# A change to a kernel

A Trainium2 kernel in raw Bass. Each change is traced through the code before it is run; then its result is given, and at the end why.

## The inputs

From the reference program:

~~~python
D_MODEL = 1024
BATCH = 1
SEQ = 256
DEPTH = 2
H_A = 8
DH_A = 128
D_CQ = 256
ROT_A = DH_A // 4
H_IDX = 8
D_IDX = 64
ROT_IDX = D_IDX // 4
TOPK_MAX = 256
Q_BLOCK = 128
ROPE_THETA = 500000.0
MAX_POS_OFFSET = 1024
N_R = 64
H_R = D_MODEL // N_R
D_R = H_R * N_R
LORA_W = 64
LORA_A = 64
LORA_V = 32
LORA_G = 128
GN_EPS = 64e-5
D_FF = ((8 * D_MODEL // 3 + 127) // 128) * 128
CONV_W = 3
LN_EPS = 1e-5
ATT_SIZES = (D_CQ, DH_A, DH_A, D_IDX, H_IDX)
RWKV_SIZES = (D_R, D_R, D_R, LORA_W, LORA_A, LORA_G)
N_ATT = sum(ATT_SIZES)
N_GATE = 2 * D_MODEL
N_RWKV = sum(RWKV_SIZES)
N_IN0 = N_ATT + N_GATE + N_RWKV
N_IN = N_IN0 + LORA_V
kernel_name = 'hybrid_dsa_rwkv7_deepnorm_trunk'
~~~

The reference program's inputs, by name, type and shape:

~~~text
x: float32 [1, 256, 1024]
positions: int32 [1, 256]
w_in0: float32 [1024, 5960]
w_in_rest: float32 [1, 1024, 5992]
b_gate: float32 [2, 2048]
g_cq: float32 [2, 256]
w_uq: float32 [2, 256, 1024]
w_iq: float32 [2, 256, 512]
g_ik: float32 [2, 64]
b_ik: float32 [2, 64]
w_oa: float32 [2, 1024, 1024]
mu_rwkv: float32 [2, 3328]
mu_vres: float32 [1, 32]
w0: float32 [2, 1024]
w2: float32 [2, 64, 1024]
a0: float32 [2, 1024]
a2: float32 [2, 64, 1024]
v0: float32 [1, 1024]
v2: float32 [1, 32, 1024]
g2: float32 [2, 128, 1024]
k_k: float32 [2, 1024]
k_a: float32 [2, 1024]
r_k: float32 [2, 16, 64]
g_lnx: float32 [2, 1024]
b_lnx: float32 [2, 1024]
w_ob: float32 [2, 1024, 1024]
w_out: float32 [2, 1024, 1024]
ln1_g: float32 [2, 1024]
ln1_b: float32 [2, 1024]
w_up: float32 [2, 1024, 5632]
conv_w: float32 [2, 3, 2816]
conv_b: float32 [2, 2816]
w_down: float32 [2, 2816, 1024]
ln2_g: float32 [2, 1024]
ln2_b: float32 [2, 1024]
~~~

## The kernel

This version passes the check below. Parts that the changes do not touch are left out, as marked.

~~~python
import math
from contextlib import ExitStack
import numpy as np
import concourse.bass as bass
from concourse import mybir
F32 = mybir.dt.float32
F32R = mybir.dt.float32r
I32 = mybir.dt.int32
U32 = mybir.dt.uint32
ALU = mybir.AluOpType
ACT = mybir.ActivationFunctionType
AX = mybir.AxisListType.X
P = 128
D = 1024
T = 256
DEPTH = 2
# ... lines 17 to 35 left out
CH = 64
NCH = T // CH
GROUPS = 4
GB = KB // GROUPS
NU = GB * NCH
NEG = -1e30
TAKEN = -3e38
# ... lines 43 to 55 stand in the diff
    return [-GAPS] * FIRST_MIDS + [GAPS * g + gap_of(g, i) for g in range(GROUPS)
                                   for i in range(1, 4 * len(round_pairs(g)), 2)]
def round_pairs(g):
    if g + 1 == GROUPS:
        return gates_of(g) + [("oa", i) for i in range(OA_EARLY)]
    return [("rkv", 3 * (g + 1) + t) for t in RKV_ORDER] + gates_of(g)
def gates_of(g):
    start = GATES_FIRST + sum(GATES_CHUNKS[:g])
    return [("gate", i) for i in range(start, start + GATES_CHUNKS[g])]
def pairs_done(g, lev=None, c=None):
# ... lines 66 to 85 left out
def scores_order(layer):
    k0, k1, v0, v1 = rkv_slots(0)[2:]
    fill = [("vres", 0)] * (layer > 0) + [k0, k1, v0]
# ... lines 89 to 115 left out
LEVELS = 6
BLOCKED = 3
HB = CH // 2
class Steps:
    def __init__(self, sem, names):
        self.sem, self.names, self.value, self.next = sem, names, {}, 0
        for r, steps in enumerate(names):
            for name in steps:
                self.value[r, name] = len(self.value) + 1
    def __call__(self, r, name):
        return self.sem, self.value[r, name]
    def inc(self, r, name):
        self.next += 1
        assert self.value[r, name] == self.next, (r, name, self.value[r, name], self.next)
        return self.sem, 1
def trunk(nc, x_in, pos_in, stream, lora_in, cpar_in, rpar_in, const_in, masks_in, out, x_dram, v_dram):
    ctx = ExitStack()
    with ctx:
        def sb(name, shape, dt=F32):
            return ctx.enter_context(nc.sbuf_tensor(name, shape, dt))
# ... lines 136 to 141 left out
        def sem(name):
            return ctx.enter_context(nc.semaphore(name))
        ps = ctx.enter_context(nc.psum_tensor("ps", [P, 8, 512], F32))
        def bank(n):
            return ps[:, n, :]
        def units(n):
# ... lines 148 to 153 stand in the diff
        def step64(n):
            return ps[:, n, 0:GB * CH].rearrange("p (b s) -> p b s", s=CH)
        def tok(n):
            return ps[:, n, :].rearrange("p (b t) -> p b t", t=T)
# ... lines 158 to 184 left out
        lg = scratch[:, 0:768]
# ... lines 186 to 195 left out
        tha, kkn = tha_kkn[:, 0, :, :], tha_kkn[:, 1, :, :]
        dA, dB, tmp = sb("dA", [P, GB, T]), sb("dB", [P, GB, T]), sb("tmp", [P, GB, T])
# ... lines 198 to 207 left out
        ak, rk = ak_rk[:, :, 0, :], ak_rk[:, :, 1, :]
        W, bt = W_bt[:, 0, :, :], W_bt[:, 1, :, :]
        kt, Vc = kt_V[:, 0, :, :], kt_V[:, 1, :, :]
        X, Y = X_Y[:, 0, :, :], X_Y[:, 1, :, :]
# ... lines 212 to 214 left out
        akV = sq
        Zs, Qs, S = sb("Zs", [P, GB, CH]), sb("Qs", [P, GB, CH]), sb("S", [P, 2, GB, CH])
        Sa = sb("Sa", [P, GB, CH])
        diag = [t[:, :, :].rearrange("p a b -> p (a b)") for t in (Zs, Qs)]
        ktV = sb("ktV", [P, (NCH - 1) * GB, CH])
        pend = sb("pend", [P, 2, GB, NCH])
        yt = sb("yt", [P, NU, CH])
# ... lines 222 to 268 left out
        def q64(h):
            return slice(64 * h, 64 * h + 64)
        def block_rows(h, i):
            return slice(64 * h + HB * i, 64 * h + HB * i + HB)
        def block_cols(i):
            return slice(HB * i, HB * i + HB)
        HEADS = (q64(0), q64(1))
        OTHER = (q64(1), q64(0))
        R = DEPTH * GROUPS
# ... lines 278 to 324 left out
        dve_dense = Steps(sem("dve_dense"), [sum([[n] if n[0] in shifted + ("oa", "ob") else
# ... lines 326 to 329 left out
        def by_layer(name, steps):
            return Steps(sem(name), [steps] * DEPTH)
        def by_round(name, steps):
            return Steps(sem(name), [steps] * R)
# ... lines 334 to 355 left out
        dve_x = Steps(sem("dve_x"), [[f"mix{i}" for i in range(4)] + [w + n for w in "AB" for n in norm_steps(l, w)]
# ... lines 357 to 359 left out
        act_lora = Steps(sem("act_lora"), [[f"w{i}" for i in lora_blocks(l)] + ["tanh"] + [f"x{i}" for i in lora_blocks(l)]
                                           for l in L2])
        dve_lora = Steps(sem("dve_lora"), [["w0", "x0", "x1", "w1"] + ["w2", "x2"] * (l > 0) for l in L2])
# ... lines 363 to 365 left out
        act_att = Steps(sem("act_att"), [["p", "ssq", "cqT", "kT", "qi", "qiT"]
# ... lines 367 to 371 left out
        dve_att = Steps(sem("dve_att"), [["wi", "kst", "kmv"] + rope("rk") + ["cq", "kic", "ki"] + rope("rki") + rope("rqi")
# ... lines 373 to 375 left out
                                         + sum([[f"causal{t}"] + sum([[f"max{t}{i}", f"rep{t}{i}"] for i in range(8)], [])
                                                + [f"sel{t}", f"selb{t}", f"keep{t}"] for t in range(TT)], [])
                                         + sum([[f"lh{g}", f"lg{g}", f"mx{g}", f"rc{g}", f"pn{g}"] for g in range(GROUPS)], [])
                                         for l in L2])
        pool_att = by_layer("pool_att", ["eps", "rs"])
        pe_prep = Steps(sem("pe_prep"), [(["ss", "zw", "za"] if r % GROUPS else ["zw", "za", "ss"]) + (["zv"] if r >= GROUPS else []) + ["rnT", "rnx"]
                                         for r in range(R)])
        act_prep = Steps(sem("act_prep"), [["kk2", "thw", "tha", "P", "Pp", "iP", "kt"]
                                           + (["thv"] if r >= GROUPS else []) for r in range(R)])
        dve_prep = Steps(sem("dve_prep"), [(["ss"] if r % GROUPS else []) + ["s", "cum", "cp"]
                                           + (["rnT", "pend"] if r % GROUPS else ["pend", "ss", "rnT"]) + [ "kkn", "k2", "kb", "arc", "bneg", "kp"]
# ... lines 387 to 404 stand in the diff
                           + sum([[f"Z{c}", f"T{c}"][0:2 if c < NCH - 1 else 1] * (c > 0) + [f"S{c}a", f"S{c}"] * (c < NCH - 1)
                                  for c in range(NCH)], []))
        dve_y = by_round("dve_y", ["y", "m", "m2", "yc", "v8", "yr", "yb1", "yb"])
        pool_y = by_round("pool_y", ["rstd"])
        block = ctx.enter_context(nc.Block())
        @block.sync
        def _(sp):
# ... lines 412 to 421 left out
            def refill(n, k, wait, value):
                sp.wait_ge(wait, value)
                src = stream[n] if isinstance(n, int) else stream[bass.ds(n, 1)].rearrange("a p d -> p (a d)")
                sp.dma_start(ring[:, k, :], src).then_inc(landed[k], 16)
# ... lines 426 to 438 left out
            while n < len(SLOTS):
# ... lines 440 to 445 left out
                wait = dve_split.sem if split else slot_used
# ... lines 447 to 462 left out
        def _(pool):
            def small_rows(l):
                if l:
                    pool.wait_ge(*pe_bonus(GROUPS * l - 1, "zg"))
                    pool.wait_ge(*pe_prep(GROUPS * l - 1, "za"))
# ... lines 468 to 519 left out
        def _(pe):
# ... lines 521 to 577 left out
            def turned_half(l, w, t):
# ... lines 579 to 585 left out
                for i in range(4):
                    for b in range(2):
                        dst = tok(banks[i])[:, b, t * P:t * P + P]
                        src = x_tok[:, t, (2 * i + b) * P:(2 * i + b + 1) * P]
                        if w == "T" and l == 0:
                            mm = pe.transpose(dst, src, ident)
                        else:
                            mm = pe.matmul(dst, src, diag[t], start=True, stop=True)
                    if w == "T":
                        mm.then_inc(*pe_x.inc(l, f"T{t}{i}"))
                    elif t:
                        mm.then_inc(*pe_x.inc(l, f"U{i}"))
            def prep_1(r):
                l, g = divmod(r, GROUPS)
                if g == 0:
                    pe.wait_ge(*dve_lora(l, "w0"))
                    pe.wait_ge(*dve_lora(l, "x0"))
                    pe.wait_ge(*act_att(l, "qT"))
                else:
                    pe.wait_ge(*act_att(l, f"o{g - 1}"))
                for b in range(GB):
                    c = slice((GB * g + b) * P, (GB * g + b) * P + P)
                    for n, (w, x) in enumerate(((lw_hi[0][:, c], lx_hi[:, 0, :]), (lw_hi[0][:, c], lx_lo[:, 0, :]),
                                                (lw_lo[:, 0, c], lx_hi[:, 0, :]))):
                        zw = pe.matmul(tok(6)[:, b, :], w[q64(0)], x[q64(0)], start=(n == 0), stop=(n == 2))
                        if b == GB - 1 and n == 2:
                            zw.then_inc(*pe_prep.inc(r, "zw"))
                        za = pe.matmul(tok(7)[:, b, :], w[q64(1)], x[q64(1)], start=(n == 0), stop=(n == 2))
                za.then_inc(*pe_prep.inc(r, "za"))
            def prep_v(r):
                l, g = divmod(r, GROUPS)
                if l:
                    pe.wait_ge(*dve_lora(l, "x2"))
                    pe.wait_ge(*act_prep(r, "thw"))
                    for b in range(GB):
                        c = (GB * g + b) * P
                        mm = pe.matmul(tok(6)[:, b, :], lw_hi[2][0:96, c:c + P], lx_hi[0:96, 2, :], start=True, stop=True)
                    mm.then_inc(*pe_prep.inc(r, "zv"))
            def prep_ss(r):
                l, g = divmod(r, GROUPS)
# ... lines 626 to 632 stand in the diff
                        j = 2 * (TT * b + t)
                        mm = pe.matmul(bank(4)[:, j:j + 2], tmp[:, b, t * P:t * P + P], C["hsel"], start=True, stop=True)
                mm.then_inc(*pe_prep.inc(r, "ss"))
            def prep_rnT(r):
                pe.wait_ge(*pool_prep(r, "rn"))
                pe.transpose(bank(4)[0:8, 128:256], rn[:, :], ident).then_inc(*pe_prep.inc(r, "rnT"))
            def prep_rnx(r):
                pe.wait_ge(*dve_prep(r, "rnT"))
                for b in range(GB):
                    for t in range(TT):
                        j = TT * b + t
                        mm = pe.matmul(tok(4)[:, b, t * P:t * P + P], C["rowsel"][0:8, j * P:j * P + P], rnT[:, :],
                                       start=True, stop=True)
# ... lines 646 to 662 stand in the diff
                    mm = product(tok(7)[:, b, :], (lw_hi[1][:, c], lw_lo[:, 1, c]), (lx_hi[:, 1, :], lx_lo[:, 1, :]), True, True)
                mm.then_inc(*pe_bonus.inc(r, "zg"))
            def att_logits(l, g):
                r = GROUPS * l + g
                pe.wait_ge(*act_wkv(r, "tokB"))
# ... lines 668 to 671 left out
                mm.then_inc(*pe_att.inc(l, f"lg{g}"))
# ... lines 673 to 682 left out
            def att_values(l, g):
                pe.wait_ge(*act_att(l, f"pT{g}"))
# ... lines 685 to 695 left out
            def crossed(dst, left, right, u, start=True, stop=True):
                for q, o in zip(HEADS, OTHER):
                    mm = pe.matmul(dst[o], left[q, u, :], right[q], start=start, stop=stop)
                return mm
            def per_block(dst, left, right, u, right_of=block_cols):
                for i in range(2):
                    for h in range(2):
                        q = block_rows(h, i)
                        mm = pe.matmul(dst[q, 0:HB], left[q, u, block_cols(i)], right[q, u, right_of(i)], start=True, stop=True)
                return mm
            def across(dst, left, right, u, i, left_cols, right_cols):
                for h in range(2):
# ... lines 708 to 713 stand in the diff
                return mm
            def turned_unit(dst, src, u, to=HEADS):
                for q, o in zip(HEADS, to):
                    mm = pe.matmul(dst[o, u, :], src[q, u, :], ident[q, q], start=True, stop=True)
                return mm
            def turned(dst, src, to=HEADS):
                for u in range(NU):
                    mm = turned_unit(dst, src, u, to)
                return mm
            def wkv(r, fill):
                l, g = divmod(r, GROUPS)
                bc = lambda c: [NCH * b + c for b in range(GB)]
                fill(0)
                pe.wait_ge(*dve_prep(r, "bneg"))
# ... lines 728 to 734 stand in the diff
                pe.wait_ge(*dve_prep(r, "kp"))
                if g:
                    pe.wait_ge(*dve_y(r - 1, "y"))
                for u in range(NU):
                    gram_b = per_head(units(2)[:, u, :], b_of, rhs[:, u, :], u)
                    if u == NU - 1:
                        gram_b.then_inc(*pe_wkv.inc(r, "gramB"))
                    for q, o in zip(HEADS, OTHER):
                        gram_k = pe.matmul(units(4)[o, u, :], k_of[q, u, :], rhs[q, u, :], start=True, stop=True)
                gram_k.then_inc(*pe_wkv.inc(r, "gramK"))
                pe.wait_ge(*(dve_prep(r, "v") if l else dve_dense(l, ("rkv", 3 * g + 2))))
                for u in range(NU):
                    tok_v = turned_unit(unit64(6), by_unit(vs_own), u, OTHER)
                    if u == NU - 1:
                        tok_v.then_inc(*pe_wkv.inc(r, "V"))
                    tok_b = turned_unit(unit64(7), b_of, u)
                tok_b.then_inc(*pe_wkv.inc(r, "tokB"))
                for n in (1, 2, 3):
                    fill(n)
                pe.wait_ge(*dve_wkv(r, "nTrb"))
                for k in range(2):
                    for u in range(4 * k, 4 * k + 4):
                        w = per_head(half64("W", k)[:, u - 4 * k, :], nT, X[:, u, :], u)
                        if u == 4 * k + 3:
                            w.then_inc(*pe_wkv.inc(r, f"W1{k}"))
                        if u == 0:
                            pe.wait_ge(*dve_wkv(r, "akrk"))
                        side = turned_unit(unit64(5), k_of, u, OTHER)
                    if k == 0:
                        fill(4)
                side.then_inc(*pe_wkv.inc(r, "tokK"))
                pe.wait_ge(*act_wkv(r, "tokB"))
                for k in range(2):
                    pe.wait_ge(*act_wkv(r, f"W1{k}"))
                    for u in range(4 * k, 4 * k + 4):
                        xw = per_head(half64("XW", k)[:, u - 4 * k, :], Y, W[:, u, :], u)
                        if u == 4 * k + 3:
                            xw.then_inc(*pe_wkv.inc(r, f"XW1{k}"))
                        side = swapped(unit64(4)[:, u, :], ak[:, u, :], Vc[:, u, :])
                    if k == 0:
                        fill(5)
                side.then_inc(*pe_wkv.inc(r, "akV"))
                step_units = sum([bc(c) for c in range(NCH - 1)], [])
# ... lines 778 to 783 stand in the diff
                                w = per_head(dst, nT, X[:, u, :], u)
                            elif lev < LEVELS - 1:
                                w = per_block(dst, nT, X, u)
                            else:
# ... lines 788 to 801 stand in the diff
                        for u in range(4 * k, 4 * k + 4):
# ... lines 803 to 825 stand in the diff
                    s_old = S[:, (c + 1) % 2, :, :]
                    y = [unit64(5)[:, u, :] for u in bc(c)]
                    if c:
                        for b, u in enumerate(bc(c)):
                            mm = per_head(step64(2)[:, b, :], a_of, s_old[:, b, :], u)
                            if b == GB - 1:
                                mm.then_inc(*pe_wkv.inc(r, f"Z{c}"))
                            crossed(y[b], r_of, s_old[:, b, :], u, start=(b == 0), stop=False)
# ... lines 834 to 839 stand in the diff
                    if g + 1 < GROUPS and c == 0:
                        prep_v(r + 1)
                        prep_rnT(r + 1)
                    pe.wait_ge(*act_wkv(r, f"Q{c}"))
                    for b, u in enumerate(bc(c)):
                        if c < NCH - 1:
                            mm = per_head(step64(2)[:, b, :], bt, Qs[:, b, :], u)
                            if b == GB - 1:
                                mm.then_inc(*pe_wkv.inc(r, f"S{c}"))
                        mm = crossed(y[b], rb, Qs[:, b, :], u, start=(c == 0), stop=(c == 0 or b == GB - 1))
                    mm.then_inc(*pe_wkv.inc(r, f"y{c}"))
# ... lines 851 to 853 left out
            for l in L2:
# ... lines 855 to 911 left out
                def queries(j):
                    w = slot(l, "uq", j)
                    if j:
                        pe.wait_ge(*act_att(l, "kT"))
# ... lines 916 to 926 left out
                def scores_of(i):
                    pe.wait_ge(*act_att(l, "qiT" if i < 2 else f"s{i - 2}"))
# ... lines 929 to 959 left out
                r0 = GROUPS * l
                first = sum([pair_pieces(l, ("gate", i), xT) for i in range(GATES_FIRST)], [])
                for k, ps_ in enumerate(([], [prep_1], [prep_ss, prep_v], [prep_rnT], [prep_rnx])):
                    for p in ps_:
                        p(r0)
# ... lines 965 to 967 left out
                    piece()
                for g in range(GROUPS):
                    gaps = {n: [] for n in range(GAPS)}
# ... lines 971 to 979 stand in the diff
                    gaps[VALUES].append(lambda: att_values(l, g))
                    def fill(n):
                        for p in gaps[n]:
                            p()
                    wkv(r0 + g, fill)
# ... lines 985 to 987 left out
                y_back(r0 + GROUPS - 1)
# ... lines 989 to 1028 left out
        def _(act):
            def shift_scaled(l, n, dst, blocks):
                act.wait_ge(*pair_done(l, n))
                src = tok(pair_at[l, n] % 2)
# ... lines 1033 to 1053 left out
            def gate(l, i):
                act.wait_ge(*pair_done(l, ("gate", i)))
                src = tok(pair_at[l, ("gate", i)] % 2)
# ... lines 1057 to 1060 left out
            def xT_out(l):
                banks = x_banks(l, "T")
                for t in range(TT):
                    for i in (0, 2) if t else range(4):
                        act.wait_ge(*pe_x(l, f"T{t}{i}"))
                        dst, src = xT[:, 2 * i:2 * i + 2, t * P:t * P + P], tok(banks[i])[:, :, t * P:t * P + P]
# ... lines 1067 to 1090 left out
            def prep_kk(r):
                l, g = divmod(r, GROUPS)
                act.wait_ge(*dve_dense(l, ("rkv", 3 * g + 1)))
                if r:
                    act.wait_ge(*pe_bonus(r - 1, "bonus"))
                for b in range(GB):
                    last = act.activation(tmp[:, b, :], ks[:, b, :], ACT.Square, scale=cp(l, "k_k", GB * g + b))
                last.then_inc(*act_prep.inc(r, "kk2"))
            def prep_tanh(r, what, bias, dst, src):
                g = r % GROUPS
                act.wait_ge(*pe_prep(r, {"thw": "zw", "tha": "za", "thv": "zv"}[what]))
                for b in range(GB):
                    last = act.activation(dst[:, b, :], tok(src)[:, b, :], ACT.Tanh, scale=0.5, bias=dp(bias, GB * g + b))
                last.then_inc(*act_prep.inc(r, what))
            def prep_exp(r):
                g = r % GROUPS
                act.wait_ge(*dve_prep(r, "cp"))
                act.activation(flat(dA), flat(dB), ACT.Exp, scale=-DECAY).then_inc(*act_prep.inc(r, "P"))
                act.activation(flat(dC), flat(dC), ACT.Exp, scale=-DECAY).then_inc(*act_prep.inc(r, "Pp"))
                act.activation(flat(dB), flat(dB), ACT.Exp, scale=DECAY).then_inc(*act_prep.inc(r, "iP"))
                act.wait_ge(*pe_prep(r, "ss"))
                act.wait_ge(*act_prep(r, "tha"))
# ... lines 1113 to 1115 left out
                last.then_inc(*act_prep.inc(r, "kt"))
            def y_square(r):
                act.wait_ge(zeroed, 3)
                act.wait_ge(*dve_y(r, "yc"))
                act.activation(sq[:, :, :], yt[:, :, :], ACT.Square, scale=N_R ** -0.5, bias=half[:, 8:9]).then_inc(*act_y.inc(r, "sq"))
            def y_norm(r):
                l, g = divmod(r, GROUPS)
                act.wait_ge(*pe_yT(r, "yT"))
# ... lines 1124 to 1127 left out
                last.then_inc(*act_y.inc(r, "yn"))
            def att_exp(l, g):
# ... lines 1130 to 1134 left out
                last.then_inc(*act_att.inc(l, f"e{g}"))
            def att_pT(l, g):
                act.wait_ge(*pe_att(l, f"pT{g}"))
                act.copy(pT, ps[:, 6:8, 0:384]).then_inc(*act_att.inc(l, f"pT{g}"))
            def att_o(l, g):
                act.wait_ge(*pe_att(l, f"o{g}"))
                act.copy(oT[:, 2 * g:2 * g + 2, :], tok(6)).then_inc(*act_att.inc(l, f"o{g}"))
            def levels(r, lev):
                for k in range(2):
                    act.wait_ge(*pe_wkv(r, f"W{lev}{k}"))
                    n = CH if lev < BLOCKED else HB
                    act.copy(W[:, 4 * k:4 * k + 4, 0:n], half64("W", k)[:, :, 0:n]).then_inc(*act_wkv.inc(r, f"W{lev}{k}"))
                    if lev > 1:
                        mids_up_to(r // GROUPS, mids_by(GAPS * (r % GROUPS) + 1 + 2 * lev + k))
                if lev == 1:
                    act.wait_ge(*pe_wkv(r, "tokK"))
                    act.copy(kt, unit64(5)).then_inc(*act_wkv.inc(r, "tokK"))
                    if r % GROUPS:
                        y_square(r - 1)
                    mids_up_to(r // GROUPS, mids_by(GAPS * (r % GROUPS) + 4))
                    act.wait_ge(*pe_wkv(r, "akV"))
                    if r % GROUPS:
# ... lines 1157 to 1169 stand in the diff
                    act.wait_ge(v_saved, 16 * GROUPS)
                    act.dma_start(flat(vf), v_dram[0]).then_inc(v_back, 16)
                xT_out(l)
# ... lines 1173 to 1180 left out
                act.copy(xr_hi, flat(xT)).then_inc(*act_parts.inc(l, "xr"))
# ... lines 1182 to 1185 left out
                act.copy(p_tok[:, :, 512:N_ATT], bank(4)[:, 0:T].rearrange("p (t n) -> p t n", t=TT)[:, :, 0:N_ATT - 512]
                         ).then_inc(*act_att.inc(l, "p"))
                act.wait_ge(*act_att(l, "p"))
# ... lines 1189 to 1191 left out
                last.then_inc(*act_att.inc(l, "ssq"))
# ... lines 1193 to 1196 left out
                for i in lora_blocks(l):
# ... lines 1198 to 1200 left out
                    act.copy(lw_hi[i][0:n, :], lora_w[0:n, i, :]).then_inc(*act_lora.inc(l, f"w{i}"))
# ... lines 1202 to 1208 left out
                last.then_inc(*act_att.inc(l, "cqT"))
# ... lines 1210 to 1213 left out
                act.copy(kiT[q64(1), 1, :], bank(7)[q64(1), T:2 * T]).then_inc(*act_att.inc(l, "kT"))
                act.wait_ge(*act_lora(l, "tanh"))
                act.copy(lx_hi[:, 0, :], lora[:, 0, :]).then_inc(*act_lora.inc(l, "x0"))
# ... lines 1217 to 1219 left out
                act.copy(lx_hi[:, 1, :], lora[:, 1, :]).then_inc(*act_lora.inc(l, "x1"))
                def index_queries():
# ... lines 1222 to 1224 left out
                    last.then_inc(*act_att.inc(l, "qi"))
                def queries(j):
# ... lines 1227 to 1229 left out
                    last.then_inc(*act_att.inc(l, f"q{j}"))
                def index_turned():
# ... lines 1232 to 1234 left out
                    last.then_inc(*act_att.inc(l, "qiT"))
                def scores_of(i):
# ... lines 1237 to 1239 left out
                    act.activation(rel[:, i % 2, :], bank(2 + i % 2), ACT.Relu).then_inc(*act_att.inc(l, f"s{i}"))
                if l:
# ... lines 1242 to 1246 left out
                    act.copy(lx_hi[0:LORA_V, 2, :], lora[0:LORA_V, 2, :]).then_inc(*act_lora.inc(l, "x2"))
# ... lines 1248 to 1272 left out
                rkv(l, 0, 2)
                act.wait_ge(*pe_att(l, "qT"))
                for i in range(4):
                    last = act.copy(qT[:, 2 * i:2 * i + 2, :], tok(4 + i))
                last.then_inc(*act_att.inc(l, "qT"))
                prep_kk(r0)
                prep_tanh(r0, "thw", "hw0", dA, 6)
                prep_tanh(r0, "tha", "ha0", tha, 7)
                prep_exp(r0)
                gate(l, 0)
                if l:
                    prep_tanh(r0, "thv", "hv0", thv, 6)
                for i in range(1, GATES_FIRST):
                    gate(l, i)
                    if i == 1:
                        mids_up_to(l, FIRST_MIDS + 1)
                for g in range(GROUPS):
                    r = r0 + g
                    nxt = g + 1 < GROUPS
                    if r:
                        act.wait_ge(*pe_wkv(r - 1, f"y{NCH - 1}"))
                    act.copy(Y, stack.unsqueeze(1).broadcast_to([P, NU, CH])).then_inc(*act_wkv.inc(r, "resetY"))
# ... lines 1295 to 1300 left out
                    act.wait_ge(*pe_wkv(r, "V"))
                    act.copy(Vc, unit64(6)).then_inc(*act_wkv.inc(r, "Vc"))
                    act.wait_ge(*pe_wkv(r, "tokB"))
                    act.copy(bt, unit64(7)).then_inc(*act_wkv.inc(r, "tokB"))
                    mids_up_to(l, mids_by(GAPS * g + 1))
                    for lev in range(LEVELS):
# ... lines 1307 to 1309 left out
                            att_exp(l, g)
                        if lev == 3:
                            act.wait_ge(*pe_bonus(r, "zg"))
# ... lines 1313 to 1322 stand in the diff
                            else:
                                gate(l, i)
                        if lev == 4:
# ... lines 1326 to 1328 left out
                        if not nxt and lev == 4:
                            act.copy(o_hi[0], blocks(oT, 0, 4)).then_inc(*act_parts.inc(l, "o0"))
                    att_o(l, g)
                    if not nxt:
                        act.wait_ge(*act_att(l, f"o{g}"))
                        act.copy(o_hi[1], blocks(oT, 4, 4)).then_inc(*act_parts.inc(l, "o1"))
                    if nxt:
                        prep_tanh(r + 1, "thw", "hw0", dA, 6)
                        prep_tanh(r + 1, "tha", "ha0", tha, 7)
                    for c in range(NCH):
                        mids_up_to(l, mids_by(GAPS * g + 13 + 3 * c))
                        for kind, i in pairs_done(g, c=c - 1):
                            if kind == "gate":
                                gate(l, i)
                            elif kind == "rkv":
                                rkv(l, g + 1, i % 3)
# ... lines 1345 to 1349 left out
                        if c == 1 and nxt and l:
                            prep_tanh(r + 1, "thv", "hv0", thv, 6)
# ... lines 1352 to 1356 left out
                def yb_high(j):
                    act.wait_ge(*dve_y(r0 + GROUPS - 2 + j, "yb"))
# ... lines 1359 to 1377 left out
                for i in range(FB):
# ... lines 1379 to 1390 left out
                    act.copy(hid_hi[i], th).then_inc(*act_dense.inc(l, (n, "hi")))
# ... lines 1392 to 1396 left out
        def _(dve):
            def shift_add(l, n, dst, blocks):
                dve.wait_ge(*act_dense(l, n))
                src = tok(pair_at[l, n] % 2)
# ... lines 1401 to 1503 left out
            def update(r, dst, name, which, lev, k):
                out, mask, src = dst[:, 4 * k:4 * k + 4, :], mask_of(which, lev, 4), half64("XW", k)
                if lev == LEVELS - 1:
                    out, mask, src = out[:, :, HB:CH], mask[:, :, HB:CH], src[:, :, 0:HB]
                elif lev >= BLOCKED:
                    out, mask = [t.rearrange("p u (i s) -> p u i s", i=2) for t in (out, mask)]
                    src = src[:, :, 0:HB].unsqueeze(2).broadcast_to([P, 4, 2, HB])
# ... lines 1511 to 1584 left out
            def bonus(r):
                dve.wait_ge(*pe_bonus(r, "bonus"))
                dve.tensor_tensor(flat(bv), bank(6), flat(vs_own), ALU.mult).then_inc(*dve_bv.inc(r, "bv"))
# ... lines 1588 to 1704 left out
            def x_columns(l):
                for i in (1, 3):
                    dve.wait_ge(*pe_x(l, f"T1{i}"))
                    dst, src = xT[:, 2 * i:2 * i + 2, P:T], tok(x_banks(l, "T")[i])[:, :, P:T]
# ... lines 1709 to 1740 left out
            for l in L2:
                r0 = GROUPS * l
# ... lines 1743 to 1825 left out
                def scores_of(i):
# ... lines 1827 to 1829 left out
                    for j, h in enumerate(heads):
                        wi = p_tok[:, t, C_IW + h:C_IW + h + 1]
                        src = rel[:, i % 2, j * n:j * n + n]
# ... lines 1833 to 2011 left out
                for i in range(FB):
                    n = ("up", i)
                    c, th = conv[i % 2][:, 0, :], conv[i % 2][:, 1, :]
                    src = tok(pair_at[l, n] % 2)
# ... lines 2016 to 2059 left out
    for lev in range(LEVELS):
# ... lines 2061 to 2066 left out
def kernel(**inputs):
# ... lines 2068 to 2101 left out
    for name, v in arrays.items():
        arrays[name] = v = np.ascontiguousarray(v)
        args.append(nc.dram_tensor(name, v.shape, mybir.dt.from_np(v.dtype), kind="ExternalInput").ap())
    args.append(nc.dram_tensor("out_dram", (T, D), F32, kind="ExternalOutput").ap())
    args.append(nc.dram_tensor("x_saved_dram", (T, D), F32, kind="Internal").ap())
    args.append(nc.dram_tensor("v_saved_dram", (GROUPS, P, GB * T), F32, kind="Internal").ap())
# ... lines 2108 to 2110 left out
~~~

## The check

Each version is built for the chip and then run in the instruction-level simulator with its race detector on. The run must end, and the outputs must be finite and agree with the reference within bounds. A version can fail by a data race, a semaphore race, a deadlock, NaN or inf, wrong values, a read of memory that it has not written, or a refusal by the build. The simulator fills memory that was never written with NaN and refuses most reads of bytes that still belong to an earlier tile.

## Change 1, to the kernel above

~~~diff
--- before.py
+++ after.py
@@ -43,13 +43,14 @@
 RING = 4
 GATES_FIRST = 3
 GATES_CHUNKS = [1,1,1,2]
-LEVEL_GAPS = [[1, 5, 6, 7, 9, 10]] + [[0, 1, 5, 6, 9, 10]] * (GROUPS - 1)
+LEVEL_GAPS = [[1, 5, 6, 7, 9, 10]] + [[0, 1, 5, 6, 8, 10]] * (GROUPS - 1)
 CHUNK_GAPS = [[14, 15, 17, 18, 19, 20, 21, 22, 23, 24]] * (GROUPS - 1) + [[14, 15, 16, 17, 18, 19, 20, 21, 22, 23]]
 OA_EARLY = 2
 RKV_ORDER = (1, 0, 2)
 FIRST_MIDS = 2 + 3 * GB
 GAPS = 14 + 3 * NCH
-LOGITS, Y_BACK, BONUS, PROBS, SQUARES, VALUES = 3, 7, 8, 11, 12, 13
+LOGITS, PROBS, SQUARES, VALUES = 3, 11, 12, 13
+OUT_GATE, BONUS = [8] + [7] * (GROUPS - 1), [8] + [9] * (GROUPS - 1)
 def gap_of(g, piece):
     return (LEVEL_GAPS[g] + CHUNK_GAPS[g])[piece]
 def mid_gaps():
@@ -148,6 +149,9 @@
             return ps[:, n:n + 2, :].rearrange("p k (u s) -> p (k u) s", s=P)
         def unit64(n):
             return ps[:, n, :].rearrange("p (u s) -> p u s", s=CH)
+        def rkv64(c):
+            a = (c + 1) % NCH * GB * CH
+            return ps[:, 2, a:a + GB * CH].rearrange("p (b s) -> p b s", s=CH)
         def half64(what, k):
             a = 4 * CH * ("W", "XW").index(what)
             return ps[:, 2 + k, a:a + 4 * CH].rearrange("p (u s) -> p u s", s=CH)
@@ -387,18 +391,18 @@
                                            + (["v1", "v2", "v"] if r >= GROUPS else []) + ["rkk"] for r in range(R)])
         pool_prep = by_round("pool_prep", ["rn"])
         pe_wkv = by_round("pe_wkv", ["gramB", "gramK", "V", "tokB"]
-                          + sum([[f"W{l}0", f"W{l}1"] + {1: ["tokK"], 2: ["rkV"]}.get(l, [])
-                                 + (["XW10", "XW11", "akV"] if l == 1 else ["XW20", "ktV", "XW21"] if l == 2 else
+                          + sum([[f"W{l}0"] + ["ktV"] * (l == 2) + [f"W{l}1"] + {1: ["tokK"]}.get(l, [])
+                                 + (["XW10", "XW11", "akV"] if l == 1 else
                                     [f"XW{l}{k}" if l < LEVELS - 1 else f"WtY{l}{k}" for k in range(2)]) for l in lv], [])
                           + sum([[f"Z{c}"] * (c > 0) + [f"Q{c}"] + ([f"S{c}"] if c < NCH - 1 else []) + [f"y{c}"]
                                  for c in range(NCH)], []))
-        pe_bonus = by_round("pe_bonus", ["bonus", "zg"])
+        pe_bonus = Steps(sem("pe_bonus"), [["zg", "bonus"] if r % GROUPS else ["bonus", "zg"] for r in range(R)])
         act_g = by_round("act_g", ["g"])
         dve_bv = by_round("dve_bv", ["bv"])
         pe_yT = by_round("pe_yT", ["yT"])
-        act_wkv = by_round("act_wkv", ["resetY", "Vc", "tokB"] + sum([[f"W{l}0", f"W{l}1"] + ["tokK", "akV"] * (l == 1) + ["ktV"] * (l == 2) + ["rkV"] * (l == 3)
+        act_wkv = by_round("act_wkv", ["resetY", "Vc", "tokB"] + sum([[f"W{l}0", f"W{l}1"] + ["tokK", "akV"] * (l == 1) + ["ktV"] * (l == 2)
                                                                            for l in lv], [])
-                           + [f"Q{c}" for c in range(NCH)])
+                           + [f"Q{c}" for c in range(NCH)] + ["rkV"])
         act_y = by_round("act_y", ["sq", "yn"])
         dve_wkv = by_round("dve_wkv", ["Y0", "X0", "nTrb", "akrk"]
                            + sum([([f"X{l}{k}"] if l < LEVELS - 1 else []) + [f"Y{l}{k}"] for l in lv for k in range(2)], [])
@@ -626,7 +630,7 @@
                 if g == 0:
                     pe.wait_ge(*act_att(l, "qT"))
                 else:
-                    pe.wait_ge(*act_wkv(r - 1, "ktV"))
+                    pe.wait_ge(*act_wkv(r - 1, "akV"))
                 pe.wait_ge(*act_prep(r, "kk2"))
                 for b in range(GB):
                     for t in range(TT):
@@ -646,17 +650,17 @@
                 mm.then_inc(*pe_prep.inc(r, "rnx"))
             def y_back(r):
                 pe.wait_ge(*dve_y(r, "yr"))
-                if (r + 1) % GROUPS:
-                    pe.wait_ge(*dve_att(r // GROUPS, f"lh{(r + 1) % GROUPS}"))
-                else:
-                    pe.wait_ge(*act_att(r // GROUPS, f"o{GROUPS - 1}"))
+                pe.wait_ge(*act_att(r // GROUPS, f"o{GROUPS - 1}"))
                 mm = turned(unit64(6), yt, OTHER)
                 mm.then_inc(*pe_yT.inc(r, "yT"))
             def bonus(r):
                 l, g = divmod(r, GROUPS)
                 pe.wait_ge(*dve_prep(r, "rkk"))
-                pe.wait_ge(*(act_y(r - 1, "yn") if g else dve_att(l, f"lg{g}")))
+                pe.wait_ge(*(act_y(r - 1, "yn") if g else dve_att(l, f"lh{g}")))
                 pe.matmul(bank(6), C["bones"], flat(tmp), start=True, stop=True).then_inc(*pe_bonus.inc(r, "bonus"))
+            def out_gate(r):
+                l, g = divmod(r, GROUPS)
+                pe.wait_ge(*dve_att(l, f"lg{g}"))
                 pe.wait_ge(*dve_lora(l, "w1"))
                 for b in range(GB):
                     c = slice((GB * g + b) * P, (GB * g + b) * P + P)
@@ -708,6 +712,8 @@
                     q, o = block_rows(h, i), block_rows(h, 1 - i)
                     mm = pe.matmul(dst[o, 0:HB], left[q, u, left_cols], right[q, u, right_cols], start=True, stop=True)
                 return mm
+            def joined(u):
+                return across(half64("XW", u // 4)[:, u % 4, :], W, Y, u, 1, block_cols(0), block_cols(1))
             def swapped(dst, left, right):
                 for q, o in zip(HEADS, OTHER):
                     mm = pe.matmul(dst[q], left[o], right[o], start=True, stop=True)
@@ -728,7 +734,7 @@
                 if g == 0:
                     pe.wait_ge(*act_att(l, "s5"))
                 else:
-                    pe.wait_ge(*act_wkv(r - 1, f"Q{NCH - 1}"))
+                    pe.wait_ge(*act_wkv(r - 1, "rkV"))
                 arc = arcs[r % 2]
                 a_of, r_of = arc[:, :, 0, :], arc[:, :, 1, :]
                 rhs = arc[:, :, :, :].rearrange("p u a s -> p u (a s)")
@@ -778,6 +784,9 @@
                 for lev in range(2, LEVELS):
                     for k in range(2):
                         pe.wait_ge(*dve_wkv(r, f"X{lev - 1}{k}"))
+                        if lev == LEVELS - 1 and k == 1:
+                            pe.wait_ge(*act_wkv(r, f"W{lev}0"))
+                            pe.wait_ge(*dve_wkv(r, f"Y{lev - 1}0"))
                         for u in range(4 * k, 4 * k + 4):
                             dst = half64("W", k)[:, u - 4 * k, :]
                             if lev < BLOCKED:
@@ -788,14 +797,26 @@
                                 w = across(dst, nT, X, u, 0, block_cols(1), block_cols(0))
                             if u == 4 * k + 3:
                                 w.then_inc(*pe_wkv.inc(r, f"W{lev}{k}"))
-                            if lev == 2:
+                            if lev == LEVELS - 1 and k == 1:
+                                wty = joined(u - 4)
+                            if lev == 2 and u < len(step_units):
                                 if u == 0:
                                     pe.wait_ge(*act_wkv(r, "tokK"))
-                                side = swapped(unit64(5)[:, u, :], rk[:, u, :], Vc[:, u, :])
-                        if lev == 2 and k == 1:
-                            side.then_inc(*pe_wkv.inc(r, "rkV"))
+                                v = step_units[u]
+                                side = swapped(unit64(5)[:, u, :], kt[:, v, :], Vc[:, v, :])
+                                if u == len(step_units) - 1:
+                                    side.then_inc(*pe_wkv.inc(r, "ktV"))
                         if k == 0:
                             fill(2 + 2 * lev)
+                    if lev == LEVELS - 1:
+                        wty.then_inc(*pe_wkv.inc(r, f"WtY{lev}0"))
+                        fill(3 + 2 * lev)
+                        pe.wait_ge(*act_wkv(r, f"W{lev}1"))
+                        pe.wait_ge(*dve_wkv(r, f"Y{lev - 1}1"))
+                        for u in range(4, NU):
+                            wty = joined(u)
+                        wty.then_inc(*pe_wkv.inc(r, f"WtY{lev}1"))
+                        continue
                     for k in range(2):
                         pe.wait_ge(*act_wkv(r, f"W{lev}{k}"))
                         pe.wait_ge(*dve_wkv(r, f"Y{lev - 1}{k}"))
@@ -803,23 +824,21 @@
                             dst = half64("XW", k)[:, u - 4 * k, :]
                             if lev < BLOCKED:
                                 mm = per_head(dst, Y, W[:, u, :], u)
-                            elif lev < LEVELS - 1:
+                            else:
                                 mm = per_block(dst, Y, W, u, lambda i: block_cols(0))
-                            else:
-                                mm = across(dst, W, Y, u, 1, block_cols(0), block_cols(1))
-                            if lev == 2 and u < len(step_units):
+                            if lev == 2 and g:
                                 if u == 0:
-                                    pe.wait_ge(*act_wkv(r, "akV"))
-                                v = step_units[u]
-                                side = swapped(unit64(4)[:, u, :], kt[:, v, :], Vc[:, v, :])
-                                if u == len(step_units) - 1:
-                                    side.then_inc(*pe_wkv.inc(r, "ktV"))
-                        mm.then_inc(*pe_wkv.inc(r, f"XW{lev}{k}" if lev < LEVELS - 1 else f"WtY{lev}{k}"))
+                                    pe.wait_ge(*dve_y(r - 1, "yr"))
+                                    pe.wait_ge(*dve_att(l, f"lh{g}"))
+                                side = turned_unit(unit64(6), yt, u, OTHER)
+                                if u == NU - 1:
+                                    side.then_inc(*pe_yT.inc(r - 1, "yT"))
+                        mm.then_inc(*pe_wkv.inc(r, f"XW{lev}{k}"))
                         if k == 0:
                             fill(3 + 2 * lev)
                 if g + 1 < GROUPS:
                     prep_1(r + 1)
-                pe.wait_ge(*act_wkv(r, "rkV"))
+                pe.wait_ge(*act_wkv(r, "ktV"))
                 for c in range(NCH):
                     if c:
                         pe.wait_ge(*dve_wkv(r, f"S{c - 1}"))
@@ -834,6 +853,7 @@
                     fill(14 + 3 * c)
                     pe.wait_ge(*dve_wkv(r, f"Z{c}" if c else f"Y{LEVELS - 1}1"))
                     for b, u in enumerate(bc(c)):
+                        swapped(rkv64(c)[:, b, :], rk[:, u, :], Vc[:, u, :])
                         mm = per_head(step64(3)[:, b, :], Y, Zs[:, b, :] if c else akV[:, u, :], u)
                     mm.then_inc(*pe_wkv.inc(r, f"Q{c}"))
                     fill(15 + 3 * c)
@@ -971,9 +991,8 @@
                     for n, p in enumerate(sum([pair_pieces(l, p, xT) for p in round_pairs(g)], [])):
                         gaps[gap_of(g, n)].append(p)
                     gaps[LOGITS].append(lambda: att_logits(l, g))
-                    if g:
-                        gaps[Y_BACK].append(lambda: y_back(r0 + g - 1))
-                    gaps[BONUS].append(lambda: bonus(r0 + g))
+                    gaps[BONUS[g]].append(lambda: bonus(r0 + g))
+                    gaps[OUT_GATE[g]].append(lambda: out_gate(r0 + g))
                     gaps[PROBS].append(lambda: att_probs(l, g))
                     if g + 1 < GROUPS:
                         gaps[SQUARES].append(lambda: prep_ss(r0 + g + 1))
@@ -1157,13 +1176,21 @@
                         act.wait_ge(*dve_y(r - 1, "v8"))
                     act.copy(akV[:, :, :], unit64(4)).then_inc(*act_wkv.inc(r, "akV"))
                 if lev == 2:
+                    act.copy(ktV[:, :, :], unit64(5)[:, 0:(NCH - 1) * GB, :]).then_inc(*act_wkv.inc(r, "ktV"))
                     if r % GROUPS:
                         y_norm(r - 1)
-                    act.wait_ge(*pe_wkv(r, "ktV"))
-                    act.copy(ktV[:, :, :], unit64(4)[:, 0:(NCH - 1) * GB, :]).then_inc(*act_wkv.inc(r, "ktV"))
             def chunk(r, c):
                 act.wait_ge(*pe_wkv(r, f"Q{c}"))
                 act.copy(Qs[:, :, :], step64(3)).then_inc(*act_wkv.inc(r, f"Q{c}"))
+                steps = {NCH - 2: range(NCH - 1), NCH - 1: [NCH - 1]}.get(c, [])
+                if len(steps):
+                    n, a = len(steps), (steps[0] + 1) % NCH * GB * CH
+                    src = ps[:, 2, a:a + n * GB * CH].rearrange("p (c b s) -> p c b s", b=GB, s=CH)
+                    dst = yt[:, :, :].rearrange("p (b c) s -> p c b s", b=GB)[:, steps[0]:steps[0] + n]
+                    for q, o in zip(HEADS, OTHER):
+                        last = act.copy(dst[o], src[q])
+                    if c == NCH - 1:
+                        last.then_inc(*act_wkv.inc(r, "rkV"))
             for l in L2:
                 r0 = GROUPS * l
                 if l:
@@ -1313,10 +1340,6 @@
                             if g:
                                 act.wait_ge(*dve_y(r - 1, "yb"))
                             act.copy(gT[:, :, :], tok(7)).then_inc(*act_g.inc(r, "g"))
-                            act.wait_ge(*pe_wkv(r, "rkV"))
-                            for q, o in zip(HEADS, OTHER):
-                                last = act.copy(yt[o, :, :], unit64(5)[q])
-                            last.then_inc(*act_wkv.inc(r, "rkV"))
                         for kind, i in pairs_done(g, lev=lev - 1):
                             if kind == "rkv":
                                 rkv(l, g + 1, i % 3)
~~~

### Trace

1. Hunks in order.
- Constants: piece 4 of groups 1-3 moves from gap 9 to 8. `Y_BACK` goes. `BONUS` is 8/9 and `OUT_GATE` 8/7 (g=0 / g>0).
- `rkv64(c)`: bank 2, columns `(c+1)%4*128`.
- Step lists: `pe_wkv` loses rkV, and ktV sits between W20 and W21. `pe_bonus` is zg, bonus for g>0. `act_wkv` has rkV after Q3.
- `prep_ss` waits for akV. `y_back` keeps only the last-round wait. `bonus` and `out_gate` are split. `joined` is new.
- `gramB` waits for rkV of r-1.
- Level 2: ktV goes to bank 5 inside the W loop, yT to bank 6 inside the XW loop. Level 5 is interleaved with `joined`.
- Chunks: `swapped(rkv64(c)...)`. ACT copies ktV from bank 5, and rkV in `chunk`. The old rkV copy goes.

2. Increment order at level 2. GB=2, NCH=4, NU=8, so `step_units` has 6 entries. u=3 gives W20, u=5 ktV, u=7 W21. The list reads W20, ktV, W21: equal. The XW loop then gives XW20 and XW21, and yT once at u=7 on its own semaphore. Final rounds use `y_back(r0 + GROUPS - 1)`, so every round increments yT once, in order.

3. Does ACT read ktV from bank 5 without a wait? The removed line is `act.wait_ge(*pe_wkv(r, "ktV"))`. In `levels(r,2)` ACT has already waited for W21, a higher value of the same semaphore, and the Trainium skill's tensor engine page has matmuls completing in program order. The W21 wait covers it. ACT increments W20, W21, ktV, matching its list.

4. Bank 5 life. tokK is written at level 1 and copied by ACT into `kt`. ktV overwrites after `pe.wait_ge(*act_wkv(r, "tokK"))`, which also covers `kt` as operand; Vc precedes tokB, already waited for. The chunks write y into bank 5 after `pe.wait_ge(*act_wkv(r, "ktV"))`. akV precedes ktV in the ACT list, so the first Q matmul's akV read is ordered. Bank 4's last ACT reader is now akV, which is what `prep_ss` names.

5. Level 5 for k=0: wait X40, units 0..3, W50, `fill(12)`. For k=1: wait X41, act W50, Y40; then units 4..7 write bank 3 columns 0..255 while `joined(0..3)` writes bank 2 from column 256. W51 comes at u=7, then WtY50, `fill(13)`, waits for W51 and Y41, `joined(4..7)`, WtY51. The list is W50, W51, WtY50, WtY51: equal. ACT's W50 copy needs only the W50 increment plus work from gaps up to 11, so these printed waits close no cycle. `continue` skips no other fill.

6. yT inside XW2. At u=0 PE waits for `dve_y(r - 1, "yr")` and `lh{g}`, before XW20 is incremented; earlier, gap 7 came after it. Could DVE place yr behind X20? The DVE order is left out. yr needs the squares, and ACT does `y_square` at level 1 before akV, so its inputs exist in time. ACT's `y_norm` follows the W21 and ktV copies, so it does not block PE. Only the unseen DVE order stays open.

7. Bonus and gate. For g=0 both are at gap 8, appended bonus then out_gate, matching bonus, zg. For g>0 zg is at gap 7 and bonus at gap 9, matching zg, bonus. Bank 7 waits for lg. Bank 6 waits for yn, or lh at g=0; which banks lh and lg read is in left-out lines. `prep_kk` waits for "bonus", for g>0 now the later value, and the pool waits for "zg" before new lora rows, which only zg among the two seems to need. ACT reaches gT at level 3 after zg at gap 7. PE's gap 9 waits for yn, produced at level 2: no cycle.

8. `rkv64` addresses. c=0,1,2 take columns 128, 256, 384; c=3 takes 0..127. For c=0, the old W and XW contents of bank 2 were read before W50 and Y51, both waited for. For c=3, columns 0..127 held Z3, and PE waits for dve Z3 first; S2 was waited for at the top; there is no S3. All are closed start/stop products, and the open y accumulation is in bank 5, so no bits of it are cleared.

9. ACT reads. At c=2 it reads columns 128..511 after Q2, whose increment follows all three products. At c=3 it reads 0..127. Destination `(b c)` with b=2 is unit 4b+c, equal to `bc(c)`. Shapes [64,3,2,64] and [64,1,2,64] match. rkV is incremented once, after Q3. The next overwrite, gramB at g>0, waits for rkV.

10. Bank conflict? ACT increments Q2 and then reads bank 2 columns 128.. while PE may write S2 at columns 0..127. The PSUM page calls this a hardware collision. Would this check flag it? In the version that passes, W of the next level waits only for `X{lev-1}{k}`, while the Y update still reads `half64("XW", k)` in the same bank: the same unordered pattern on disjoint columns. Since that version passes, this alone is weak evidence of a failure here.

11. `yt` ordering. ACT's overwrite follows `y_norm(r-1)`, which waited for yT(r-1), so PE's reads are over. The reader after it is DVE's "y". Formerly PE waited for ACT rkV before the chunks, so y3 implied it; now y3 implies only ACT Q3, and the last copy follows Q3. DVE must itself wait for `act_wkv(r, "rkV")`. Those lines are left out and unchanged. A wait by name would move automatically with the list.

12. Lifetime of `rk`: it is now read in the chunks. The next akrk write comes after the next gram products, issued later on PE, provided the unseen DVE wait names gramK. Moving piece 4 to gap 8 leaves odd pieces, and so the mids, unchanged.

13. Weighing. Every printed list matches its increments and every printed address reuse has a wait. The riskiest new access is ACT's rkV copy from bank 2: Q2/Q3 order its source and gramB's wait on rkV closes the overwrite. Left open are DVE's own wait before "y" (a data race if missing), DVE's order of yr, and the bank overlap. The forecast is a pass, with a data race as the main alternative.

Verdict before the run: it passes the check (chance of passing: 66 in 100).

### Result

The version failed with a data race.

~~~text
PsumBankConflict: PSUM bank conflict (core 0): PE WRITE(ps) and the earlier Activation READ(ps) both use PSUM bank 2, partitions 0-31, and nothing orders them: the earlier instruction is Activation instruction #126 and engine PE is only synchronized with Activation instructions through #125.
Prior Instruction I-11734 : ACT TensorCopy out=[dt.float32@yt_set+32768:[[512, 64], [64, 3], [256, 2], [1, 64]]] in=[dt.float32@ps_set+1152:[[4096, 64], [1, 384]]] 
Current Instruction I-1540 :  PE Matmult wait:S[act_wkv]>=19 out=[dt.float32@ps_set+1024:[[4096, 64], [1, 64]]] in=[dt.float32@Qs_set:[[128, 64], [1, 64]], dt.float32@W_bt_set+640:[[1024, 64], [1, 64]]] start_tensor_calc=True stop_tensor_calc=True tile_size=(64, 64) tile_position=(0, 0) 
~~~

## Trying a fix

Step 10 found it: Activation #126 is the c=2 `rkV` copy (bank 2, column 128), I-1540 the S2 matmul at column 0; its wait, 19, reaches only Q2, #125. Copying after Q3 clears S2, Z3 and Q3 products; y3 should again imply `rkV` (step 11).

~~~diff
--- before.py
+++ after.py
@@ -861,5 +861,5 @@
                         prep_v(r + 1)
                         prep_rnT(r + 1)
-                    pe.wait_ge(*act_wkv(r, f"Q{c}"))
+                    pe.wait_ge(*act_wkv(r, f"Q{c}" if c < NCH - 1 else "rkV"))
                     for b, u in enumerate(bc(c)):
                         if c < NCH - 1:
@@ -1183,6 +1183,5 @@
                 act.wait_ge(*pe_wkv(r, f"Q{c}"))
                 act.copy(Qs[:, :, :], step64(3)).then_inc(*act_wkv.inc(r, f"Q{c}"))
-                steps = {NCH - 2: range(NCH - 1), NCH - 1: [NCH - 1]}.get(c, [])
-                if len(steps):
+                for steps in (range(NCH - 1), [NCH - 1]) if c == NCH - 1 else ():
                     n, a = len(steps), (steps[0] + 1) % NCH * GB * CH
                     src = ps[:, 2, a:a + n * GB * CH].rearrange("p (c b s) -> p c b s", b=GB, s=CH)
@@ -1190,5 +1189,5 @@
                     for q, o in zip(HEADS, OTHER):
                         last = act.copy(dst[o], src[q])
-                    if c == NCH - 1:
+                    if steps[0] == NCH - 1:
                         last.then_inc(*act_wkv.inc(r, "rkV"))
             for l in L2:
~~~

After Q3 the chunk loop writes bank 2 no more, and the next printed writer, gramB, waits for `rkV`. Both copies precede the single increment, so the count stays. The wait before y3 closes no cycle, because ACT needs only Q3, and it orders a DVE read of `yt` behind y3. The main risk is a fault in later rounds: the DVE place of yr, or the banks behind lh, hidden so far by the stop in round 0. Chance of passing: 77 in 100.

The patched version passed the check.

The run confirms the bank 2 ordering; the patched version was not run on a chip. It cures the race and gives up the early copies at c=2. The y3 wait is a guess at left-out DVE lines, untested alone, and may be needless order. The forecast's "next printed writer, gramB, waits for `rkV`" holds for g>0; at g=0 that wait is `pe.wait_ge(*act_att(l, "s5"))`, after scores in `bank(2 + i % 2)`. In the patched version PE waits for `rkV` before y3, so those later writes follow the copies as well.

## Why change 1 failed

The Trainium skill's PSUM page keeps two engines apart per bank × quadrant, not by address. Before the change ACT read rkV from bank 5, and PE waited for that copy before the chunks.

A chip could be harmed too, if the two accesses overlap in time: the page measured a TensorE write against a ScalarE read there as `PSUM_COLLISION`, with readers mostly getting wrong data.

The trace in hindsight. Step 10 found the exact pair, "reads bank 2 columns 128.. while PE may write S2 at columns 0..127", and then discounted it as "weak evidence". It assumed that the passing kernel holds the same unordered pattern in the W and Y updates. The printed lines do not establish that pattern, and a likeness could not order this pair anyway.

The printed order was enough: `Q2` is incremented on the `Qs` copy before the bank 2 reads, and PE waits for nothing later before it writes `S2`.

Step 8 closed the reuse by columns. It also missed that PE at c=3 writes `Z3` and `rkv64(3)` in bank 2 with no printed wait for ACT's first copies. Steps 9 and 13 guard `gramB`; that holds for columns 128..511, but the next writes to the bank are `S2` and then `Z3`. Step 13's "every printed address reuse has a wait" therefore answered the wrong question.

The missing DVE wait that steps 11 and 13 held possible is not what the message reports. Since the patched version makes y3 imply `rkV`, its pass does not settle whether DVE waits by itself.

To carry over. When a copy out of PSUM is placed after the increment that releases another engine, check every access of that engine to the same bank and quadrant before its next wait that covers the copy, whatever the columns. A supposed likeness to code that passed orders nothing.
